# A change to a kernel

A Trainium2 kernel in raw Bass. Each change is traced through the code before it is run; then its result is given, and at the end why.

## The inputs

From the reference program:

~~~python
D_MODEL = 1024
BATCH = 1
SEQ = 128
DEPTH = 1
DEC_BATCH = 1
DEC_SEQ = 512
PAST_LEN = 128
GRID_W = 64
HEAD_DIM = 64
N_Q_HEADS = 8
N_KV_HEADS = 2
GROUP = N_Q_HEADS // N_KV_HEADS
ATTN_WIDTH = N_Q_HEADS * HEAD_DIM
KV_WIDTH = N_KV_HEADS * HEAD_DIM
RG_WIDTH = D_MODEL - ATTN_WIDTH
RG_BLOCKS = 8
RG_BLOCK = RG_WIDTH // RG_BLOCKS
CONV_W = 4
C_LRU = 8.0
N_EXPERTS = 16
CAP_FACTOR = 2
D_EXPERT = 1024
Q_BLOCK = 128
ROPE_THETA = 10000.0
NORM_EPS = 1e-6
ALPHA = (2.0 * DEPTH) ** 0.25
BETA = (8.0 * DEPTH) ** -0.25
IN_WIDTH = ATTN_WIDTH + 2 * KV_WIDTH + 2 * RG_WIDTH
kernel_name = "hybrid_gqa_rglru_ec_moe_diffusion_step"
_drawn_inputs = setup_inputs
def setup_inputs(seed: int = 0) -> dict:
    key = jax.random.key(seed)
    ks = jax.random.split(key, 32)
    nrm = lambda k, s, sc: jax.random.normal(k, s, jnp.float32) * sc
    D = D_MODEL
    u = jax.random.uniform(ks[15], (DEPTH, 2, RG_WIDTH), jnp.float32, 0.9, 0.999)
    s = u ** (1.0 / C_LRU)
    rg_lambda = jnp.log(s) - jnp.log1p(-s)
    return {
        'x_prompt': nrm(ks[0], (BATCH, SEQ, D), 1.0),
        'x_sample': nrm(ks[1], (DEC_BATCH, DEC_SEQ, D), 1.0),
        'cache_k': nrm(ks[2], (DEC_BATCH, DEPTH, PAST_LEN, N_KV_HEADS, HEAD_DIM), 1.0),
        'cache_v': nrm(ks[3], (DEC_BATCH, DEPTH, PAST_LEN, N_KV_HEADS, HEAD_DIM), 1.0),
        'state_h': nrm(ks[4], (DEC_BATCH, DEPTH, 2, RG_WIDTH), 0.5),
        'c': nrm(ks[5], (DEC_BATCH, D), 1.0),
        'c_ctx': nrm(ks[6], (D,), 1.0),
        'w_mod': nrm(ks[7], (DEPTH, D, 6 * D), D ** -0.5),
        'b_mod': nrm(ks[8], (DEPTH, 6 * D), 0.02),
        'w_in': nrm(ks[9], (DEPTH, D, IN_WIDTH), D ** -0.5),
        'q_norm_g': 1.0 + nrm(ks[10], (DEPTH, HEAD_DIM), 0.02),
        'k_norm_g': 1.0 + nrm(ks[11], (DEPTH, HEAD_DIM), 0.02),
        'conv_w': nrm(ks[12], (DEPTH, CONV_W, RG_WIDTH), CONV_W ** -0.5),
        'conv_b': nrm(ks[13], (DEPTH, RG_WIDTH), 0.02),
        'w_rg_a': nrm(ks[14], (DEPTH, 2, RG_BLOCKS, RG_BLOCK, RG_BLOCK), RG_BLOCK ** -0.5),
        'b_rg_a': nrm(ks[16], (DEPTH, 2, RG_WIDTH), 0.02),
        'w_rg_x': nrm(ks[17], (DEPTH, 2, RG_BLOCKS, RG_BLOCK, RG_BLOCK), RG_BLOCK ** -0.5),
        'b_rg_x': nrm(ks[18], (DEPTH, 2, RG_WIDTH), 0.02),
        'rg_lambda': rg_lambda,
        'w_out': nrm(ks[19], (DEPTH, D, D), BETA * D ** -0.5),
        'ln1_g': 1.0 + nrm(ks[20], (DEPTH, D), 0.02),
        'ln1_b': nrm(ks[21], (DEPTH, D), 0.02),
        'w_router': nrm(ks[22], (DEPTH, D, N_EXPERTS), D ** -0.5),
        'w_gate_up': nrm(ks[23], (DEPTH, N_EXPERTS, D, 2 * D_EXPERT), D ** -0.5),
        'w_down': nrm(ks[24], (DEPTH, N_EXPERTS, D_EXPERT, D), BETA * D_EXPERT ** -0.5),
        'ln2_g': 1.0 + nrm(ks[25], (DEPTH, D), 0.02),
        'ln2_b': nrm(ks[26], (DEPTH, D), 0.02),
    }
def setup_inputs(seed=0):
    import zlib
    import numpy as np
    out = dict(_drawn_inputs(seed))
    spreads = {}
    factors = {'cache_k': 7.295,
     'cache_v': 7.531,
     'q_norm_g': 8.0,
     'k_norm_g': 7.863,
     'b_rg_a': 21.993,
     'b_rg_x': 6.879,
     'ln2_b': 2.803}
    for name, (base, spread) in spreads.items():
        noise = np.random.default_rng([zlib.crc32(name.encode()), seed]).standard_normal(out[name].shape)
        drawn = base * np.exp(spread * noise) if base else spread * noise
        out[name] = __import__('jax').numpy.asarray(drawn.astype(out[name].dtype))
    for name, factor in factors.items():
        out[name] = (out[name] * factor).astype(out[name].dtype)
    return out
~~~

## The kernel

This version passes the check below. Parts that the changes do not touch are left out, as marked.

~~~python
from contextlib import ExitStack
import numpy as np
import concourse.bass as bass
from concourse import mybir
F32 = mybir.dt.float32
F32R = mybir.dt.float32r
U32 = mybir.dt.uint32
ALU = mybir.AluOpType
ACT = mybir.ActivationFunctionType
AX = mybir.AxisListType
P = 128
D = 1024
# ... lines 13 to 18 stand in the diff
HD, NQ, NKV = 64, 8, 2
QW, KVW = NQ * HD, NKV * HD
QKV = QW + 2 * KVW
RG = 512
RJ = RG // P
NE, CAP_S, CAP_P = 16, 64, 16
SL = CAP_S + CAP_P
# ... lines 26 to 28 left out
SCALE = HD ** -0.5
C_LRU = 8.0
MG = 33
GRID_W = 64
RING = 8
WR = 8
EB = 4
GU_PIECES = 8
E_PIECES = 3 * KC
# ... lines 38 to 45 stand in the diff
        _build(nc, ctx, t)
def _build(nc, ctx, t):
    def sem(name):
        return ctx.enter_context(nc.semaphore(name))
# ... lines 50 to 53 left out
    Dz = Cz + 20736
    Ez = Dz + 65536
    Fz = Ez + 40960
    assert Fz + 40960 <= nc.sbuf_usable_end
    small = [base]
    def at(name, shape, off, dt=F32):
        return nc.alloc_sbuf_tensor_at(name, shape, dt, offset=off)
# ... lines 61 to 71 left out
    iota_tok = consts[:, P + 256:P + 256 + NT]
    cols = tile("cols", [P, R_END])
# ... lines 74 to 94 left out
    idx_slot = tile("idx_slot", [SL, NE + 1])
# ... lines 96 to 102 left out
    topf = tile("topf", [NE, SL])
    ring = at("ring", [P, RING, 1024], Bz)
    xt = at("xt", [P, CH, D], Cz)
    XRW = 648
    xr = at("xr", [P, RJ, XRW], Cz)
# ... lines 108 to 113 stand in the diff
    thx = [at("thx0", [P, RJ, NT], Dz + 2 * B10), at("thx1", [P, RJ, NT], Ez + 2 * B10)]
    hst = [at("hst0", [P, RJ, NT], Dz + 3 * B10), at("hst1", [P, RJ, NT], Dz + 4 * B10)]
    b_row = at("b_row", [MG, D], Dz + 5 * B10)
    m_row = [at("m_row0", [MG, D], Dz + 5 * B10 + 4096), at("m_row1", [MG, D], Dz + 5 * B10 + 8192)]
    Hh = at("Hh", [P, KC, NT], Ez, F32R)
    Hl = at("Hl", [P, KC, NT], Ez + 20480, F32R)
# ... lines 120 to 137 left out
    h2T = at("h2T", [P, KC, P], Fz + 8192)
    G1 = [at("G1s", [P, D], Fz + 12288), at("G1p", [P, D], Fz + 16384)]
    ln1g = at("ln1g", [P, D], Fz + 20480)
    ln1b = at("ln1b", [P, D], Fz + 24576)
# ... lines 142 to 147 stand in the diff
    G2 = at("G2", [SL, D], Fz + 32768)
    ysc = at("ysc", [SL, D], Fz + 36864)
    o = Dz
    Xh, Xl, Yh, Yl, ST = [], [], [], [], []
# ... lines 152 to 165 left out
    PS = ctx.enter_context(nc.psum_tensor("PS", [P, 4096], F32))
    def bank(b, lo=0, hi=512, rows=P):
        return PS[0:rows, 512 * b + lo:512 * b + hi]
    rt_w = t["w_router"][0].rearrange("(k p) e -> p k e", p=P)
    w_mod_v = t["w_mod"][0].rearrange("(k p) (g n) -> p k g n", p=P, n=D)
    w_in_v = t["w_in"][0].rearrange("(k p) n -> p k n", p=P)
# ... lines 172 to 174 left out
    mods_dram = nc.dram_tensor("mods_scratch", (4, 2, D), F32, kind="Internal").ap()
    h2_dram = nc.dram_tensor("h2_scratch", (NT, D), F32, kind="Internal").ap()
    y_s = t["y_sample"][0].rearrange("(c p) d -> p c d", p=P)
    x_s = t["x_sample"][0].rearrange("(c p) d -> p c d", p=P)
# ... lines 179 to 184 stand in the diff
    mod_used, mrow_ok, mrow_t, modT_ok = sem("mod_used"), sem("mrow_ok"), sem("mrow_t"), sem("modT_ok")
    var_ok, rstd_ok, xn_ok = sem("var_ok"), sem("rstd_ok"), sem("xn_ok")
    h_t, hmod_ok, h_lo = sem("h_t"), sem("hmod_ok"), sem("h_lo")
    split_hi, split_lo, wa_used = sem("split_hi"), sem("split_lo"), sem("wa_used")
    q_ps, q_free, sq_ok, v_ok, ss_ok, rs_ok = sem("q_ps"), sem("q_free"), sem("sq_ok"), sem("v_ok"), sem("ss_ok"), sem("rs_ok")
    qr_ok, qk_t, qk_ok = sem("qr_ok"), sem("qk_t"), sem("qk_ok")
# ... lines 191 to 197 stand in the diff
    s_ps, nmax_ok, exp_ok, prob_ok, pt_ps, pt_ok, pv_ps, cat_hi, cat_lo = (
        sem("s_ps"), sem("nmax_ok"), sem("exp_ok"), sem("prob_ok"), sem("pt_ps"), sem("pt_ok"), sem("pv_ps"),
        sem("cat_hi"), sem("cat_lo"))
    out_ps, out_free, g1_in, var2_ok, rstd2_ok, norm_ok, x1_ok, acc_ok = (
        sem("out_ps"), sem("out_free"), sem("g1_in"), sem("var2_ok"), sem("rstd2_ok"), sem("norm_ok"), sem("x1_ok"),
        sem("acc_ok"))
    mod2_in, sc2_in, h_ok, h_out = sem("mod2_in"), sem("sc2_in"), sem("h_ok"), [sem("h_out0"), sem("h_out1")]
    x2_t, h2_ok, lg_ps, lmax_ok, lexp_ok, aff_ok, aff_t = (sem("x2_t"), sem("h2_ok"), sem("lg_ps"), sem("lmax_ok"),
                                                           sem("lexp_ok"), sem("aff_ok"), sem("aff_t"))
    top_ok, top_t, slot_ok = sem("top_ok"), sem("top_t"), sem("slot_ok")
    idx_ready, tok_ready = sem("idx_ready"), sem("tok_ready")
    gathered, x_t = [sem("gathered0"), sem("gathered1")], sem("x_t")
    g2_in, pre_ok, W_hi, W_lo, W_used = sem("g2_in"), sem("pre_ok"), sem("W_hi"), sem("W_lo"), sem("W_used")
    X_hi, X_lo, act_ok, hrow_ok, ht_ps, ht_hi, ht_lo = (
        sem("X_hi"), sem("X_lo"), sem("act_ok"), sem("hrow_ok"), sem("ht_ps"), sem("ht_hi"), sem("ht_lo"))
    y_ok, y_hi, y_lo, cb_ps, cb_free = sem("y_ok"), sem("y_hi"), sem("y_lo"), sem("cb_ps"), sem("cb_free")
    last_ps, last_add = sem("last_ps"), sem("last_add")
    ln2_in, var3_ok, rstd3_ok, norm3_ok, y_out, pool_out = (
        sem("ln2_in"), sem("var3_ok"), sem("rstd3_ok"), sem("norm3_ok"), sem("y_out"), sem("pool_out"))
    stored = sem("stored")
# ... lines 218 to 224 stand in the diff
        bm_rows = t["b_mod"][0].rearrange("(r p) -> r p", p=P)
        for r0, src in ((R_C, t["c"][0].rearrange("(r p) -> r p", p=P)),
# ... lines 227 to 234 left out
            sp.dma_start(ring[r0:r0 + src.shape[0], 7, 0:P], src).then_inc(rows_in, 16)
            if r0 == R_C:
                sp.dma_start(consts[:], t["consts"]).then_inc(const_in, 16)
        def stream(u, dst, src):
            v = u - 4
            if u == 3:
                sp.wait_ge(rows_t, 1)
            if v >= U_O:
# ... lines 243 to 250 stand in the diff
        def slots(u, w=1024):
# ... lines 252 to 269 stand in the diff
                    src = w_gu_v[e][:, 2 * (unit % 4):2 * (unit % 4) + 2, m, unit // 4, :]
                    dst = ring[:, 2 * (unit % 4):2 * (unit % 4) + 2, 512 * m:512 * m + 512]
                else:
                    src = w_dn_v[e][:, 2 * (unit - 8) + m, :]
# ... lines 274 to 280 stand in the diff
                sp.wait_ge(W_lo, i * BODY_PIECES + (2 * m + 2))
                expert_dma((m + 4) % 12, EB * i + (m + 4) // 12)
        for m in range(12 * EB - 4):
            sp.wait_ge(W_lo, (NE // EB - 1) * BODY_PIECES + 2 * m + 2)
            expert_dma((m + 4) % 12, NE - EB + (m + 4) // 12)
        for c in range(CH):
            sp.wait_ge(y_out, c + 1)
            sp.dma_start(y_s[:, c, :] if c < PC else t["y_prompt"][0], xt[:, c, :]).then_inc(stored, 16)
        sp.wait_ge(stored, 16 * CH)
    @block.gpsimd
    def _(pool):
        seq = [0]
        def link(ins):
            seq[0] += 1
            ins.then_inc(pool_seq, 1)
            pool.wait_ge(pool_seq, seq[0])
# ... lines 297 to 317 left out
        for g, w in ((0, t["w_rg_a"]), (1, t["w_rg_x"])):
            for h in range(2):
                for d in range(2):
                    pool.dma_start(BD[64 * h:64 * h + 64, 8 * g + 4 * d:8 * g + 4 * d + 4, 64 * h:64 * h + 64],
# ... lines 322 to 328 stand in the diff
                pool.dma_start(b_row[row:row + 1, :], t["b_mod"][:, (m + 2) * D:(m + 3) * D]).then_inc(brow_in, 16)
            pool.wait_ge(mod_row, m + 1)
            for s, row in ((0, 0), (1, 32)):
                pool.dma_start(mods_dram[m, s:s + 1, :], m_row[m % 2][row:row + 1, :]).then_inc(row_out[m % 2], 16)
        pool.wait_ge(h_done, 2)
        for d, col in ((0, NT - 1), (1, N_S)):
# ... lines 335 to 348 stand in the diff
            pool.dma_start(dst[:], src.partition_broadcast(P)).then_inc(done, 16)
        def rstds(c, done):
            link(pow_mhalf(rstd[:, c:c + 1], mv[:, c, 1:2], 1, 1.0))
            pool.tensor_scalar(nmr[:, c:c + 1], mv[:, c, 0:1], rstd[:, c:c + 1], -1.0, ALU.mult, ALU.mult).then_inc(done, 1)
# ... lines 353 to 355 left out
        for c in range(CH):
            pool.wait_ge(var2_ok, 2 * c + 1)
            rstds(c, rstd2_ok)
            if c == PC:
                pool.dma_start(sc2[1][:], mods_dram[2, 1].partition_broadcast(P)).then_inc(sc2_in, 16)
            if c:
                h_store(c - 1)
# ... lines 363 to 372 stand in the diff
            pool.tensor_copy(idx_now[b][:], idx_u[:, e]).then_inc(idx_ready, 1)
            pool.wait_ge(idx_ready, count)
# ... lines 375 to 377 left out
        def y_parts(b, count, e1):
            pool.wait_ge(y_ok, count)
            pool.tensor_copy(tok_now[:], idx_slot[:, e1]).then_inc(tok_ready, 1)
            pool.wait_ge(tok_ready, count)
            wait_taker()
            pool.tensor_scalar(ST[b][:], iota_tok[0:SL, :], tok_now[:], None, ALU.is_equal)
            pool.wait_ge(y_hi, count)
# ... lines 385 to 390 stand in the diff
                    pool.wait_ge(x_t, 2 * EB * i + 2 * b)
                    gather((b + 1) % 2, bass.ds(EB * i + (b + 1), 1), EB * i + (b + 2))
                else:
# ... lines 394 to 400 stand in the diff
        for c in range(CH):
            pool.wait_ge(var3_ok, c + 1)
# ... lines 403 to 405 left out
    def pt_evac(act, u):
# ... lines 407 to 410 left out
        if c < PC:
            act.activation(PT[:, :, c * P:(c + 1) * P], PS[:, 2048:2048 + NT].rearrange("p (k n) -> p k n", k=5),
                           ACT.Copy).then_inc(pt_ok, 1)
        else:
            act.activation(PTp[:], PS[:, 2048:2048 + P], ACT.Copy).then_inc(pt_ok, 1)
    def cat_evac(act, j):
        act.wait_ge(pv_ps, 2 * j + 2)
# ... lines 418 to 423 stand in the diff
        act.wait_ge(nb_ok, 1)
        act.wait_ge(ct_zero, 1)
# ... lines 426 to 442 stand in the diff
            if k >= 2:
                act.wait_ge(h_lo, k - 1)
            act.activation(hmod[k % 2][:, 0:N_S], bank(4 + 2 * (k % 2)), ACT.Identity,
# ... lines 446 to 452 stand in the diff
            act.activation(qT[:, :, o:o + P], bank(4).rearrange("p (j n) -> p j n", j=4), ACT.Copy)
            o = c * P if c < PC else N_S + PAST
            act.activation(kT[:, :, o:o + P], bank(5, 0, 256).rearrange("p (j n) -> p j n", j=2), ACT.Copy).then_inc(qk_ok, 1)
# ... lines 456 to 462 stand in the diff
                act.wait_ge(ss_ok, c)
            act.activation(sq[:, 0:QW], bank(b), ACT.Square)
            act.activation(sq[:, QW:QW + KVW], bank(b + 1, 0, KVW), ACT.Square).then_inc(sq_ok, 1)
            act.activation(V[:, c if c < PC else 5, :], bank(b + 1, KVW, 2 * KVW), ACT.Copy).then_inc(v_ok, 1)
# ... lines 467 to 469 left out
        act.wait_ge(pads_ok, 1)
        for j in range(8):
# ... lines 472 to 508 stand in the diff
            act.wait_ge(nmax_ok, u + 1)
            if u >= 3:
                act.wait_ge(pt_ps, u - 2)
            act.activation(prob[u % 3][:, 0:w], PS[:, 1024 * (u % 2):1024 * (u % 2) + w], ACT.Exp,
                           bias=nmax[:, u % 2:u % 2 + 1], scale=SCALE, accum_out=ssum[:, u % 2:u % 2 + 1]).then_inc(exp_ok, 1)
            if u >= 1:
# ... lines 515 to 524 stand in the diff
            return act.activation(dst, src, ACT.Identity, bias=nmr[:, c:c + 1], scale=rstd[:, c:c + 1])
        def h2_evac(c):
# ... lines 527 to 559 left out
        with act.Fori(0, NE // EB) as i:
            for b in range(EB):
                for q in range(E_PIECES):
# ... lines 563 to 576 left out
                    if q in T_STEP:
                        h = T_STEP.index(q)
                        act.wait_ge(ht_ps, 2 * EB * i + (2 * b + h + 1))
                        act.activation(HTh[:, 4 * h:4 * h + 4, :], bank(6, 0, 4 * SL).rearrange("p (k s) -> p k s", k=4),
                                       ACT.Copy).then_inc(ht_hi, 1)
# ... lines 582 to 586 left out
    def _(pe):
        def three(out, w, x, first, last):
            pe.matmul(out, w[0], x[0], start=first, stop=False)
            pe.matmul(out, w[1], x[0], start=False, stop=False)
            return pe.matmul(out, w[0], x[1], start=False, stop=last)
        pe.wait_ge(rows_in, 16 * 9)
# ... lines 593 to 599 stand in the diff
                for half in range(2):
                    last = pe.matmul(bank(b + half, rows=MG), cT[:, k, :],
                                     ring[:, k, 512 * half:512 * half + 512], start=(k == 0), stop=(k == KC - 1))
                last.then_inc(mod_used, 1)
# ... lines 604 to 635 left out
        for c in range(CH):
# ... lines 637 to 649 left out
            last.then_inc(q_ps, 1)
            if c >= 2:
                qk_transposes(c - 2)
        for j in range(8):
# ... lines 654 to 657 left out
            else:
                pe.wait_ge(r_ok, j - 1)
            for k in range(KC):
# ... lines 661 to 668 stand in the diff
            if j == 1:
                qk_transposes(CH - 1)
                pe.wait_ge(qk_ok, CH)
# ... lines 672 to 677 left out
        for n in range(16):
            d, g, j = n // 8, (n // 4) % 2, n % 4
            b = 2 * ((n + 1) % 2)
            if n < 2:
                pe.wait_ge(r_ok, 7 + n)
            else:
# ... lines 684 to 699 stand in the diff
            rows = slice(64 * (h % 2), 64 * (h % 2) + 64)
            j, g, b = h // 2, h // (NQ // NKV), 2 * (u % 2)
            if u >= 2:
                pe.wait_ge(exp_ok, u - 1)
            if c < PC:
                q = qT[rows, j, c * P:(c + 1) * P]
                pe.matmul(bank(b), q, kT[rows, g, 0:N_S], start=True, stop=True)
                pe.matmul(bank(b + 1, 0, PAST), q, kT[rows, g, N_S:N_S + PAST], start=True, stop=True).then_inc(s_ps, 1)
            else:
                pe.matmul(bank(b, 0, N_P), qT[rows, j, N_S:NT], kT[rows, g, N_S + PAST:N_S + PAST + N_P],
                          start=True, stop=True).then_inc(s_ps, 1)
# ... lines 711 to 717 stand in the diff
            for k in range(5):
                pe.matmul(PS[r0:r0 + 64, 3072:3584], V[:, k, g * HD:(g + 1) * HD], PT[:, k, :],
                          start=(k == 0), stop=(k == 4))
            pe.matmul(PS[r0:r0 + 64, 3584:3584 + N_P], V[:, 5, g * HD:(g + 1) * HD], PTp[:],
# ... lines 722 to 746 left out
        def logits(c):
            pe.wait_ge(h2_ok, c + 1)
            for k in range(KC):
# ... lines 750 to 756 stand in the diff
            if c >= 2:
                pe.wait_ge(out_free, c - 1)
            for k in range(KC):
                if c == 0:
                    pe.wait_ge(split_lo, 16 + k + 1)
# ... lines 762 to 773 left out
        pe.wait_ge(aff_ok, 1)
        for c in range(CH):
# ... lines 776 to 781 stand in the diff
        def x_transposes(b, h, count):
            if h == 0:
# ... lines 784 to 792 left out
        for half in range(2):
            last = pe.matmul(bank(4 + half, rows=SL), ST[2][:, 0:SL], ST[2][:, 0:512], start=True, stop=True)
        last.then_inc(W_used, WR)
        def combine(out, n, pair):
            c, half = n // 2, n % 2
            for b in pair:
                lhs = ST[b][:, c * P:(c + 1) * P]
                pe.matmul(out, lhs, Yh[b][:, 512 * half:512 * half + 512], start=(b == pair[0]), stop=False)
                last = pe.matmul(out, lhs, Yl[b][:, 512 * half:512 * half + 512], start=False, stop=(b == pair[1]))
            return last
        with pe.Fori(0, NE // EB) as i:
            for b in range(EB):
                for q in range(E_PIECES):
# ... lines 806 to 842 left out
                    if r >= 0 and r % CB_EVERY == 0 and r // CB_EVERY < 10:
                        g = r // CB_EVERY
                        if g == 0:
# ... lines 846 to 859 stand in the diff
    def _(dve):
        seq = [0]
        def link(ins):
            seq[0] += 1
            ins.then_inc(dve_seq, 1)
            dve.wait_ge(dve_seq, seq[0])
# ... lines 866 to 890 left out
        dve.tensor_scalar(nsp[:, 0, :], acc, -1.0, None, ALU.mult).then_inc(nsp_ok, 1)
        dve.wait_ge(rstd_ok, 1)
        for c in range(CH):
            dve.tensor_scalar(xt[:, c, :], xt[:, c, :], mv[:, c, 0:1], rstd[:, c:c + 1],
                              ALU.subtract, ALU.mult).then_inc(xn_ok, 1)
        def mod_cols(g, b, w, plus):
            dve.wait_ge(mrow_t, g + 1)
            src = bank(b, 0, MG * KC).rearrange("p (k m) -> p k m", m=MG)
            for s_ in range(2):
# ... lines 900 to 916 stand in the diff
        dve.memset(xr[:, :, 646:648], 0.0).then_inc(pads_ok, 1)
# ... lines 918 to 921 left out
        for c in range(CH):
            b = 2 * (c % 2)
            dve.wait_ge(sq_ok, c + 1)
            dve.tensor_reduce(ssq[:, c % 2, :], heads(sq[:], 10), AX.X, ALU.add).then_inc(ss_ok, 1)
# ... lines 926 to 931 left out
            last = dve.tensor_tensor(heads(qn[:, QW:640], 2), heads(bank(b + 1, 0, KVW), 2),
# ... lines 933 to 935 left out
            dst = qn if c < PC else qr[c % 2]
# ... lines 937 to 942 left out
            if c < PC:
# ... lines 944 to 952 left out
                dve.tensor_tensor(t1, x1, cs(1), ALU.mult)
                link(dve.tensor_tensor(t2, x2, cs(0), ALU.mult))
                link(dve.tensor_tensor(y2, t1, t2, ALU.add))
            dve.tensor_copy(kd[c % 2][:].rearrange("p (g h d) -> p g h d", g=2, h=2),
# ... lines 957 to 963 stand in the diff
            dve.wait_ge(r_ok, j + 1)
            for o0, i0, w in ((0, 0, N_S), (N_S, 516, N_P)):
                def tap(m):
                    return xr[:, j, i0 + m:i0 + m + w]
# ... lines 968 to 970 left out
                for m in (1, 2):
                    link(dve.scalar_tensor_tensor(out, tap(m), cw[m], out, ALU.mult, ALU.add))
                last = dve.scalar_tensor_tensor(out, tap(3), cw[3], out, ALU.mult, ALU.add)
            last.then_inc(xc_ok, 1)
# ... lines 975 to 996 stand in the diff
                h0 = cols[:, R_H0 + 4 * d + j:R_H0 + 4 * d + j + 1]
                for o0, w, init in ((0, N_S, h0), (N_S, N_P, 0.0)):
                    a_, b_, h_ = (x_[:, j, o0:o0 + w] for x_ in (gate_r[d], gate_i[d], hst[d]))
                    if d:
                        a_, b_, h_ = a_[:, ::-1], b_[:, ::-1], h_[:, ::-1]
                    last = dve.tensor_tensor_scan(h_, a_, b_, init, ALU.mult, ALU.add)
# ... lines 1003 to 1013 stand in the diff
        for u in range(NQ * CH + 1):
            h, c = u // CH, u % CH
            if u < NQ * CH:
                w = NT if c < PC else N_P
# ... lines 1018 to 1021 left out
                dve.tensor_scalar(nmax[:, u % 2:u % 2 + 1], smax[:, u % 2:u % 2 + 1], -SCALE, None, ALU.mult).then_inc(nmax_ok, 1)
            if u:
                v = u - 1
                w = NT if v % CH < PC else N_P
                dve.wait_ge(exp_ok, u)
                link(dve.reciprocal(rsum[:, v % 2:v % 2 + 1], ssum[:, v % 2:v % 2 + 1]))
                dve.tensor_scalar(prob[v % 3][:, 0:w], prob[v % 3][:, 0:w], rsum[:, v % 2:v % 2 + 1], None,
# ... lines 1029 to 1039 stand in the diff
            dve.wait_ge(out_ps, c + 1)
            if c >= 2:
                dve.wait_ge(x2_t, c - 1)
                dve.wait_ge(h_out[c % 2], 16 * (c // 2))
            dve.tensor_tensor(h2[c % 2][:], PS[:, 1024 * (c % 2):1024 * (c % 2) + 1024], G1[0 if c < PC else 1][:],
                              ALU.mult).then_inc(out_free, 1)
            dve.wait_ge(x_again[c], 16)
            dve.wait_ge(out_free, c + 1)
# ... lines 1048 to 1092 left out
        dve.tensor_scalar(topf[:, CAP_S:SL], topi[:, CAP_S:SL], float(N_S), None, ALU.add).then_inc(top_ok, 1)
        dve.wait_ge(top_t, 1)
        dve.memset(idx_slot[:, 0:1], -1.0)
        dve.memset(g_slot[:, 0:1], 0.0)
        dve.tensor_copy(idx_u[:, 0:NE], bank(7, 0, NE, rows=SL))
# ... lines 1098 to 1103 stand in the diff
        def x_lo(b, h, count):
            dve.wait_ge(X_hi, count)
            dve.tensor_tensor(Xl[b][:, 4 * h:4 * h + 4, :], bank(6, 0, 4 * SL).rearrange("p (k s) -> p k s", k=4),
                              Xh[b][:, 4 * h:4 * h + 4, :].bitcast(F32), ALU.subtract).then_inc(X_lo, 1)
        def y_evac(count, e1, used):
            dve.wait_ge(W_used, used)
            dve.wait_ge(y_lo, count)
            dve.scalar_tensor_tensor(ysc[:], PS[0:SL, 2048:3072], g_slot[:, e1], G2[:], ALU.mult, ALU.mult).then_inc(y_ok, 1)
# ... lines 1112 to 1117 left out
        with dve.Fori(0, NE // EB) as i:
            for b in range(EB):
                for q in range(E_PIECES):
# ... lines 1121 to 1129 left out
                    if q in A_STEP:
                        h = A_STEP.index(q)
                        dve.wait_ge(act_ok, 2 * EB * i + (2 * b + h + 1))
                        dve.tensor_tensor(hrow[:], gate_act[:], bank(2 * h + 1, rows=SL), ALU.mult).then_inc(hrow_ok, 1)
                    if q in T_STEP:
                        h = T_STEP.index(q)
                        dve.wait_ge(ht_hi, 2 * EB * i + (2 * b + h + 1))
                        dve.tensor_tensor(HTl[:, 4 * h:4 * h + 4, :], bank(6, 0, 4 * SL).rearrange("p (k s) -> p k s", k=4),
                                          HTh[:, 4 * h:4 * h + 4, :].bitcast(F32), ALU.subtract).then_inc(ht_lo, 1)
                    p, r = n // 48, n % 48 - CB_START - CB_LAG
                    if r >= 0 and r % CB_EVERY == 0 and r // CB_EVERY < 10:
                        g = r // CB_EVERY
                        dve.wait_ge(cb_ps, 20 * i + (10 * p + g + 1))
# ... lines 1143 to 1148 stand in the diff
                b = 1024 * (c % 4)
                dve.wait_ge(last_ps, c + 1)
                dve.tensor_tensor(x, x, PS[:, b:b + 1024], ALU.add).then_inc(last_add, 1)
# ... lines 1152 to 1190 left out
~~~

## The check

Each version is built for the chip and then run in the instruction-level simulator with its race detector on. The run must end, and the outputs must be finite and agree with the reference within bounds. A version can fail by a data race, a semaphore race, a deadlock, NaN or inf, wrong values, a read of memory that it has not written, or a refusal by the build. The simulator fills memory that was never written with NaN and refuses most reads of bytes that still belong to an earlier tile.

## Change 1, to the kernel above

~~~diff
--- before.py
+++ after.py
@@ -13,6 +13,7 @@
 KC = D // P
 N_S, N_P = 512, 128
 NT = N_S + N_P
+HN = NT // 2
 CH = NT // P
 PC = CH - 1
 PAST = 128
@@ -38,8 +39,9 @@
 BODY_PIECES = EB * E_PIECES
 X_STEP, A_STEP, T_STEP, Y_STEP = (7, 11), (12, 20), (16, 22), 4
 PX_STEP, PT_STEP = (2, 6), (11, 18)
+RG_UNITS, W_UNITS = (5, 6, 7, 8), tuple(range(12, 36, 3))
 CB_START, CB_EVERY, CB_LAG = 7, 4, 4
-UNITS_A = (16 + 8 + 8 + 32 + 8) // 2
+UNITS_A = (16 + 8 + 24 + 8 + 8) // 2
 R_C, R_CTX, R_BM, R_CW, R_CB, R_BA, R_BX, R_LAM, R_H0, R_END = 0, 8, 16, 64, 80, 84, 92, 100, 108, 116
 def build(nc, t):
     with ExitStack() as ctx:
@@ -108,6 +110,7 @@
     gel = at("gel", [P, RJ, NT], Cz + 4 * RJ * XRW)
     WAh = at("WAh", [P, KC, 1024], Dz, F32R)
     WAl = at("WAl", [P, KC, 1024], Dz + 32768, F32R)
+    w_qkv = at("w_qkv", [P, KC, 1024], Dz + 32768)
     B10 = 4 * RJ * NT
     gate_r = [at("gate_r0", [P, RJ, NT], Dz), at("gate_r1", [P, RJ, NT], Ez)]
     gate_i = [at("gate_i0", [P, RJ, NT], Dz + B10), at("gate_i1", [P, RJ, NT], Ez + B10)]
@@ -142,6 +145,8 @@
     sc2 = [at("sc2s", [P, D], Fz + 28672), at("sc2p", [P, D], Fz + 12288)]
     sh2 = [at("sh2s", [P, D], Fz + 32768), at("sh2p", [P, D], Fz + 36864)]
     affw = at("affw", [NE, NT], Ez)
+    b5_row = at("b5_row", [MG, D], Fz + 36864)
+    m5_row = at("m5_row", [MG, D], Fz + 32768)
     Xg = [at("Xg0", [SL, D], Ez), at("Xg1", [SL, D], Ez + 4096)]
     Wl = at("Wl", [P, WR, 1024], Ez + 8192, F32R)
     Wh = at("Wh", [P, WR, 1024], Fz, F32R)
@@ -179,6 +184,7 @@
     rows_in, const_in, misc_in = sem("rows_in"), sem("const_in"), sem("misc_in")
     x_in = [sem(f"x_in{c}") for c in range(CH)]
     x_again = [sem(f"x_again{c}") for c in range(CH)]
+    w_qkv_in = [sem(f"w_qkv_in{m}") for m in range(4)]
     landed = [sem(f"landed{s}") for s in range(RING // 2)]
     cache_in = sem("cache_in")
     rows_t, ct_zero, ct_ok = sem("rows_t"), sem("ct_zero"), sem("ct_ok")
@@ -191,7 +197,7 @@
     r_ps, r_ok, pads_ok, xc_ok = sem("r_ps"), sem("r_ok"), sem("pads_ok"), sem("xc_ok")
     bd_zero, bd_in, g_ps, g_ok, th_ok, om_ok, sqr_ok = (sem("bd_zero"), sem("bd_in"), sem("g_ps"), sem("g_ok"), sem("th_ok"),
                                                          sem("om_ok"), sem("sqr_ok"))
-    rg_ok, h_done = sem("rg_ok"), sem("h_done")
+    rg_sum, rg_hi, rg_ok, h_done = sem("rg_sum"), sem("rg_hi"), sem("rg_ok"), sem("h_done")
     lam_e, nsp_ok, nb_ok = sem("lam_e"), sem("nsp_ok"), sem("nb_ok")
     brow_in, mod_row = sem("brow_in"), sem("mod_row")
     row_out = [sem("row_out0"), sem("row_out1")]
@@ -218,7 +224,7 @@
     dve_seq, pool_seq, hout = sem("dve_seq"), sem("pool_seq"), sem("hout")
     def landed_wait(eng, unit):
         eng.wait_ge(landed[unit % 4], 16 * (unit // 4 + 1))
-    U_Q, U_R, U_MB, U_O = 8, 12, 16, 32
+    U_R, U_MB, U_O, U_G = 8, 12, 24, 28
     block = ctx.enter_context(nc.Block())
     @block.sync
     def _(sp):
@@ -243,8 +249,8 @@
                 sp.wait_ge(split_lo, 16 + 2 * (v - U_O + 1))
             elif v >= U_MB:
                 sp.wait_ge(mod_used, 16 + 2 * (v - U_MB + 1))
-            elif v >= U_Q:
-                sp.wait_ge(split_lo, 2 * (v - U_Q + 1))
+            elif v >= U_R:
+                sp.wait_ge(split_lo, 8 + 2 * (v - U_R + 1))
             elif v >= 0:
                 sp.wait_ge(mod_used, 2 * (v + 1))
             sp.dma_start(dst, src).then_inc(landed[u % 4], 16)
@@ -252,18 +258,20 @@
             return ring[:, 2 * (u % 4):2 * (u % 4) + 2, 0:w]
         for u in range(8):
             stream(u, slots(u), w_mod_v[:, 2 * (u % 4):2 * (u % 4) + 2, u // 4, :])
-        for m in range(4):
-            stream(U_Q + m, slots(U_Q + m, QKV), w_in_v[:, 2 * m:2 * m + 2, 0:QKV])
-            if m == 0:
+            if u == 3:
+                for m in range(4):
+                    sp.dma_start(w_qkv[:, 2 * m:2 * m + 2, 0:QKV], w_in_v[:, 2 * m:2 * m + 2, 0:QKV]).then_inc(w_qkv_in[m], 16)
                 sp.dma_start(gqk[:, 0, :], t["q_norm_g"][0].partition_broadcast(P)).then_inc(misc_in, 16)
                 sp.dma_start(gqk[:, 1, :], t["k_norm_g"][0].partition_broadcast(P)).then_inc(misc_in, 16)
                 sp.dma_start(w_rt[:], rt_w).then_inc(misc_in, 16)
         for m in range(4):
             stream(U_R + m, slots(U_R + m), w_in_v[:, 2 * m:2 * m + 2, QKV:QKV + 2 * RG])
-        for m in range(16):
+        for m in range(12):
             stream(U_MB + m, slots(U_MB + m), w_mod_v[:, 2 * (m % 4):2 * (m % 4) + 2, 2 + m // 4, :])
         for m in range(4):
             stream(U_O + m, slots(U_O + m), w_out_v[:, 2 * m:2 * m + 2, :])
+        for m in range(4):
+            stream(U_G + m, slots(U_G + m), w_mod_v[:, 2 * m:2 * m + 2, 5, :])
         def expert_dma(unit, e):
             for m in range(2):
                 if unit < 8:
@@ -274,7 +282,7 @@
                     dst = ring[:, 2 * (unit % 4) + m, :]
                 sp.dma_start(dst, src).then_inc(landed[unit % 4], 16)
         for m in range(4):
-            sp.wait_ge(split_lo, 16 + 2 * (m + 1))
+            sp.wait_ge(mod_used, 40 + 2 * (m + 1))
             expert_dma(m, 0)
         with sp.Fori(0, NE // EB - 1) as i:
             for m in range(12 * EB):
@@ -322,7 +330,7 @@
                                    w[0, d, h::2].rearrange("j i o -> i j o")).then_inc(bd_in, 16)
         pool.wait_ge(r_ps, 8)
         link(pool.memset(b_row[:], 0.0))
-        for m in range(4):
+        for m in range(3):
             if m:
                 pool.wait_ge(mod_row, m)
             for row in (0, 32):
@@ -335,14 +343,17 @@
             pool.dma_start(t["new_h"][0, 0, d].rearrange("(j p) -> p j", p=P), hst_out[:, d, :],
                            allow_slow_non_contiguous=True
                            ).then_inc(hout, 16)
-        pool.wait_ge(rg_ok, 1)
+        link(pool.tensor_tensor(hst[0][:], hst[0][:], hst[1][:], ALU.add))
+        pool.wait_ge(r_ok, 8)
+        link(pool.tensor_tensor(hst[0][:], hst[0][:], gel[:], ALU.mult))
+        pool.memset(wait_scr[:], 0.0).then_inc(rg_sum, 1)
         for c in range(CH):
             src = x_s[:, c, :] if c < PC else t["x_prompt"][0]
             pool.dma_start(xt[:, c, :], src).then_inc(x_again[c], 16)
         pool.wait_ge(cat_lo, 4)
         pool.wait_ge(cat_hi, 4)
         pool.wait_ge(row_out[0], 64)
-        pool.wait_ge(row_out[1], 64)
+        pool.wait_ge(row_out[1], 32)
         for dst, src in ((G1[0], mods_dram[0, 0]), (ln1g, t["ln1_g"][0]), (ln1b, t["ln1_b"][0]), (sc2[0], mods_dram[2, 0]),
                          (sh2[0], mods_dram[1, 0]), (G1[1], mods_dram[0, 1]), (sh2[1], mods_dram[1, 1])):
             done = mod2_in if dst in (sc2[0], sh2[0], G1[1], sh2[1]) else g1_in
@@ -363,10 +374,11 @@
             pool.wait_ge(var2_ok, 2 * c + 2)
             rstds(c, rstd2_ok)
         h_store(CH - 1)
-        pool.dma_start(G2[0:CAP_S, :], mods_dram[3, 0].partition_broadcast(CAP_S)).then_inc(g2_in, 16)
         pool.wait_ge(h_out[0], 48)
         pool.wait_ge(h_out[1], 32)
-        pool.dma_start(G2[CAP_S:SL, :], mods_dram[3, 1].partition_broadcast(CAP_P)).then_inc(g2_in, 16)
+        link(pool.memset(b5_row[:], 0.0))
+        for row in (0, 32):
+            pool.dma_start(b5_row[row:row + 1, :], t["b_mod"][:, 5 * D:6 * D]).then_inc(brow_in, 16)
         def wait_taker():
             pool.tensor_tensor(wait_scr[:], mhalf[:, 0:1], mhalf[:, 0:1], ALU.mult)
         def gather(b, e, count):
@@ -385,6 +397,12 @@
             pool.tensor_tensor(Yl[b][:], ysc[:], Yh[b][:].bitcast(F32), ALU.subtract).then_inc(y_lo, 1)
         pool.wait_ge(slot_ok, 1)
         gather(0, slice(0, 1), 1)
+        pool.wait_ge(mod_row, 4)
+        for s, row in ((0, 0), (1, 32)):
+            pool.dma_start(mods_dram[3, s:s + 1, :], m5_row[row:row + 1, :]).then_inc(row_out[1], 16)
+        pool.wait_ge(row_out[1], 64)
+        pool.dma_start(G2[0:CAP_S, :], mods_dram[3, 0].partition_broadcast(CAP_S)).then_inc(g2_in, 16)
+        pool.dma_start(G2[CAP_S:SL, :], mods_dram[3, 1].partition_broadcast(CAP_P)).then_inc(g2_in, 16)
         with pool.Fori(0, NE // EB) as i:
             for b in range(EB):
                 if b:
@@ -394,7 +412,6 @@
                     pool.wait_ge(x_t, 2 * EB * i + 1)
                     gather(1, bass.ds(EB * i + 1, 1), EB * i + 2)
                 y_parts((b - 1) % EB, EB * i + (b + 1), bass.ds(EB * i + b, 1))
-        y_parts(EB - 1, NE + 1, slice(NE, NE + 1))
         pool.wait_ge(x_t, 2 * NE + 2)
         pool.dma_start(ln2g[:], t["ln2_g"][0].partition_broadcast(P)).then_inc(ln2_in, 16)
         pool.dma_start(ln2b[:], t["ln2_b"][0].partition_broadcast(P)).then_inc(ln2_in, 16)
@@ -418,6 +435,7 @@
         act.activation(Hh[:, j, :], PS[:, 3072:3072 + NT], ACT.Copy).then_inc(cat_hi, 1)
     @block.scalar
     def _(act):
+        act.wait_ge(rows_in, 16 * 9)
         for c in range(CH):
             src = x_s[:, c, :] if c < PC else t["x_prompt"][0]
             act.dma_start(xt[:, c, :], src).then_inc(x_in[c], 16)
@@ -426,17 +444,14 @@
         act.activation(cT[:, :, 0], cols[:, R_C:R_C + 8], ACT.Silu).then_inc(ct_ok, 1)
         act.activation(cT[:, :, 32], cols[:, R_CTX:R_CTX + 8], ACT.Silu).then_inc(ct_ok, 1)
         act.activation(nsp[:, 2, :], lscr[:, 0, :], ACT.Exp, scale=-1.0).then_inc(lam_e, 1)
+        def split_w(n, src, w):
+            act.activation(WAh[:, n % 8, 0:w], src[:, n % 8, 0:w], ACT.Copy).then_inc(split_hi, 1)
+        for k in range(KC):
+            act.wait_ge(w_qkv_in[k // 2], 16)
+            split_w(k, w_qkv, QKV)
         for g in range(2):
             act.wait_ge(mod_used, KC * (g + 1))
             act.activation(m_rowA[g][:], PS[0:MG, 1024 * g:1024 * g + 1024], ACT.Copy).then_inc(mrow_ok, 1)
-        def split_w(n, w):
-            u = (U_Q + n // 2) if n < 16 else (U_O + (n - 16) // 2)
-            landed_wait(act, u)
-            if 8 <= n < 15:
-                act.wait_ge(wa_used, n - 7)
-            if n == 15:
-                act.wait_ge(q_ps, CH)
-            act.activation(WAh[:, n % 8, 0:w], ring[:, n % 8, 0:w], ACT.Copy).then_inc(split_hi, 1)
         act.wait_ge(modT_ok, 2)
         for k in range(KC):
             act.wait_ge(h_t, k + 1)
@@ -446,7 +461,6 @@
                            bias=modT[:, 0, 0, k:k + 1], scale=modT[:, 1, 0, k:k + 1])
             act.activation(hmod[k % 2][:, N_S:NT], bank(5 + 2 * (k % 2), 0, N_P), ACT.Identity,
                            bias=modT[:, 0, 1, k:k + 1], scale=modT[:, 1, 1, k:k + 1]).then_inc(hmod_ok, 1)
-            split_w(k, QKV)
         def qk_evac(c):
             act.wait_ge(qk_t, c + 1)
             o = c * P if c < PC else N_S
@@ -456,7 +470,12 @@
         for c in range(CH):
             if c == CH - 1:
                 for n in range(8, 16):
-                    split_w(n, 1024)
+                    landed_wait(act, U_R + (n - 8) // 2)
+                    if n < 15:
+                        act.wait_ge(wa_used, n - 7)
+                    else:
+                        act.wait_ge(q_ps, CH)
+                    split_w(n, ring, 1024)
             act.wait_ge(q_ps, c + 1)
             b = 2 * (c % 2)
             if c >= 1:
@@ -472,37 +491,37 @@
             act.wait_ge(r_ps, j + 1)
             b = 2 * ((j + 1) % 2)
             if j < RJ:
-                act.activation(xr[:, j, 2:2 + N_S], bank(b), ACT.Copy)
-                act.activation(xr[:, j, 518:518 + N_P], bank(b + 1, 0, N_P), ACT.Copy).then_inc(r_ok, 1)
+                act.activation(xr[:, j, 2:2 + HN], bank(b, 0, HN), ACT.Copy)
+                act.activation(xr[:, j, 2 + HN:2 + N_S], bank(b + 1, 0, N_S - HN), ACT.Copy)
+                act.activation(xr[:, j, 518:518 + N_P], bank(b + 1, N_S - HN, HN), ACT.Copy).then_inc(r_ok, 1)
             else:
-                act.activation(gel[:, j - RJ, 0:N_S], bank(b), ACT.Gelu_apprx_tanh)
-                act.activation(gel[:, j - RJ, N_S:NT], bank(b + 1, 0, N_P), ACT.Gelu_apprx_tanh).then_inc(r_ok, 1)
+                act.activation(gel[:, j - RJ, 0:HN], bank(b, 0, HN), ACT.Gelu_apprx_tanh)
+                act.activation(gel[:, j - RJ, HN:NT], bank(b + 1, 0, HN), ACT.Gelu_apprx_tanh).then_inc(r_ok, 1)
             if j == 1:
                 qk_evac(CH - 1)
                 act.wait_ge(qk_t, CH + 1)
                 act.activation(kT[:, :, N_S:N_S + PAST], bank(5, 0, 256).rearrange("p (j n) -> p j n", j=2),
                                ACT.Copy).then_inc(qk_ok, 1)
-        for n in range(16):
-            d, g, j = n // 8, (n // 4) % 2, n % 4
-            act.wait_ge(g_ps, n + 1)
-            b = 2 * ((n + 1) % 2)
-            dst = (gate_r if g == 0 else gate_i)[d]
-            bias = cols[:, (R_BA if g == 0 else R_BX) + 4 * d + j:(R_BA if g == 0 else R_BX) + 4 * d + j + 1]
-            act.activation(dst[:, j, 0:N_S], bank(b), ACT.Sigmoid, bias=bias)
-            act.activation(dst[:, j, N_S:NT], bank(b + 1, 0, N_P), ACT.Sigmoid, bias=bias).then_inc(g_ok, 1)
-        act.wait_ge(nsp_ok, 1)
-        act.wait_ge(g_ok, 16)
         for d in range(2):
+            for n in range(8 * d, 8 * d + 8):
+                g, j = (n // 4) % 2, n % 4
+                act.wait_ge(g_ps, n + 1)
+                b = 2 * ((n + 1) % 2)
+                dst = (gate_r if g == 0 else gate_i)[d]
+                col = (R_BA if g == 0 else R_BX) + 4 * d + j
+                act.activation(dst[:, j, 0:N_S], bank(b), ACT.Sigmoid, bias=cols[:, col:col + 1])
+                act.activation(dst[:, j, N_S:NT], bank(b + 1, 0, N_P), ACT.Sigmoid, bias=cols[:, col:col + 1]).then_inc(g_ok, 1)
+            act.wait_ge(nsp_ok, 1)
+            act.wait_ge(g_ok, 8 * d + 4)
             for j in range(RJ):
                 act.activation(thx[d][:, j, :], gate_r[d][:, j, :], ACT.Tanh, scale=nsp[:, 1, 4 * d + j:4 * d + j + 1])
             for j in range(RJ):
                 last = act.activation(gate_r[d][:, j, :], gate_r[d][:, j, :], ACT.Exp,
                                       scale=nsp[:, 0, 4 * d + j:4 * d + j + 1])
             last.then_inc(th_ok, 1)
-        for d in range(2):
             act.wait_ge(om_ok, d + 1)
             act.activation(thx[d][:], thx[d][:], ACT.Sqrt).then_inc(sqr_ok, 1)
-        act.wait_ge(rg_ok, 1)
+        act.wait_ge(h_done, 2)
         for u in range(NQ * CH):
             h, c = u // CH, u % CH
             w = NT if c < PC else N_P
@@ -515,10 +534,16 @@
                 pt_evac(act, u - 1)
             if c == 2 and h % 2 == 0 and h >= 2:
                 cat_evac(act, h // 2 - 1)
-            if c == 2:
-                n = 16 + h
-                landed_wait(act, U_O + h // 2)
-                act.activation(WAh[:, h, :], ring[:, h, :], ACT.Copy).then_inc(split_hi, 1)
+            if u in RG_UNITS:
+                j = RG_UNITS.index(u)
+                act.wait_ge(rg_sum, 1)
+                act.activation(Hh[:, 4 + j, :], hst[0][:, j, :], ACT.Copy).then_inc(rg_hi, 1)
+            if u in W_UNITS:
+                k = W_UNITS.index(u)
+                if k == 0:
+                    act.wait_ge(rg_ok, RJ)
+                landed_wait(act, U_O + k // 2)
+                split_w(16 + k, ring, 1024)
         pt_evac(act, NQ * CH - 1)
         cat_evac(act, 3)
         def norm(dst, src, c):
@@ -593,7 +618,7 @@
         pe.wait_ge(const_in, 16)
         pe.transpose(bank(7, 0, R_END), ring[0:R_END, 7, 0:P], ident[0:R_END, 0:R_END]).then_inc(rows_t, 1)
         def mod_group(g, u0):
-            b = [0, 2, 4, 6, 4, 6][g]
+            b = [0, 2, 4, 6, 4, 0][g]
             for k in range(KC):
                 if k % 2 == 0:
                     landed_wait(pe, u0 + k // 2)
@@ -661,8 +686,8 @@
                 if j == 0:
                     pe.wait_ge(split_lo, 8 + k + 1)
                 w = (WAh[:, k, j * P:(j + 1) * P], WAl[:, k, j * P:(j + 1) * P])
-                three(bank(b), w, (Hh[:, k, 0:N_S], Hl[:, k, 0:N_S]), k == 0, k == KC - 1)
-                last = three(bank(b + 1, 0, N_P), w, (Hh[:, k, N_S:NT], Hl[:, k, N_S:NT]), k == 0, k == KC - 1)
+                three(bank(b, 0, HN), w, (Hh[:, k, 0:HN], Hl[:, k, 0:HN]), k == 0, k == KC - 1)
+                last = three(bank(b + 1, 0, HN), w, (Hh[:, k, HN:NT], Hl[:, k, HN:NT]), k == 0, k == KC - 1)
             last.then_inc(r_ps, 1)
             if j == 0:
                 qk_transposes(CH - 2)
@@ -684,16 +709,15 @@
                 pe.wait_ge(g_ok, n - 1)
             if n < 4:
                 pe.wait_ge(xc_ok, j + 1)
+            if n == 8:
+                pe.wait_ge(qk_ok, CH + 1)
+                mod_group(2, U_MB)
             w = BD[:, 8 * g + 4 * d + j, :]
             pe.matmul(bank(b), w, XC[:, j, 0:N_S], start=True, stop=True)
             pe.matmul(bank(b + 1, 0, N_P), w, XC[:, j, N_S:NT], start=True, stop=True).then_inc(g_ps, 1)
-        pe.wait_ge(qk_ok, CH + 1)
-        mod_group(2, U_MB)
         mod_group(3, U_MB + 4)
         pe.wait_ge(mod_row, 1)
         mod_group(4, U_MB + 8)
-        pe.wait_ge(mod_row, 2)
-        mod_group(5, U_MB + 12)
         pe.wait_ge(g_ok, 16)
         def scores(u):
             h, c = u // CH, u % CH
@@ -711,7 +735,7 @@
         def values(h):
             pe.wait_ge(pt_ok, (h + 1) * CH)
             if h == 0:
-                pe.wait_ge(mod_row, 4)
+                pe.wait_ge(mod_row, 2)
             elif h % 2 == 0:
                 pe.wait_ge(cat_lo, h // 2)
             g, r0 = h // (NQ // NKV), 64 * (h % 2)
@@ -750,7 +774,7 @@
                 last = pe.matmul(bank(6, c * NE, (c + 1) * NE), h2T[:, k, :], w_rt[:, k, :], start=(k == 0), stop=(k == KC - 1))
             last.then_inc(lg_ps, 1)
         pe.wait_ge(cat_lo, 4)
-        pe.wait_ge(rg_ok, 1)
+        pe.wait_ge(rg_ok, RJ)
         pe.wait_ge(misc_in, 48)
         for c in range(CH):
             b = 2 * (c % 2)
@@ -776,6 +800,8 @@
             out = PS[0:NE, 3584 + c * P:3584 + (c + 1) * P] if c < PC else PS[0:NE, 3072 + 256:3072 + 384]
             last = pe.transpose(out, aff[:, c, :], ident)
         last.then_inc(aff_t, 1)
+        pe.wait_ge(out_free, CH)
+        mod_group(5, U_G)
         pe.wait_ge(top_ok, 1)
         pe.transpose(bank(7, 0, NE, rows=SL), topf[:], ident[0:NE, 0:NE])
         pe.transpose(bank(7, 16, 16 + NE, rows=SL), topv[:], ident[0:NE, 0:NE]).then_inc(top_t, 1)
@@ -846,14 +872,24 @@
                             pe.wait_ge(y_lo, EB * i + (2 * p + 2))
                         pe.wait_ge(cb_free, 20 * i + (10 * p + g + 1))
                         combine(bank(7), g, (2, 3) if p == 0 else (0, 1)).then_inc(cb_ps, 1)
+        pe.wait_ge(hrow_ok, 2 * NE + 2)
+        def combine_one(n, b):
+            c, half = n // 2, n % 2
+            lhs = ST[b][:, c * P:(c + 1) * P]
+            pe.matmul(bank(n % 8), lhs, Yh[b][:, 512 * half:512 * half + 512], start=(b == 2), stop=False)
+            return pe.matmul(bank(n % 8), lhs, Yl[b][:, 512 * half:512 * half + 512], start=False, stop=(b == 3))
+        pe.wait_ge(y_lo, NE + 1)
+        for n in range(4):
+            combine_one(n, 2)
         pe.wait_ge(y_lo, NE + 2)
-        pe.wait_ge(hrow_ok, 2 * NE + 2)
         pe.wait_ge(cb_free, 20 * (NE // EB) + 1)
         pe.wait_ge(X_lo, 2 * NE + 2)
         for n in range(2 * CH):
             if n == 8:
                 pe.wait_ge(last_add, 1)
-            last = combine(bank(n % 8), n, (2, 3))
+            if n >= 4:
+                combine_one(n, 2)
+            last = combine_one(n, 3)
             if n % 2:
                 last.then_inc(last_ps, 1)
     @block.vector
@@ -900,17 +936,18 @@
                 last = dve.scalar_tensor_tensor(modT[:, w, s_, :], src[:, :, 32 * s_], plus,
                                                 cols[:, R_BM + 8 * g:R_BM + 8 * g + 8], ALU.add, ALU.add)
             last.then_inc(modT_ok, 1)
+        def split_lo_w(n, src, w):
+            dve.wait_ge(split_hi, n + 1)
+            dve.tensor_tensor(WAl[:, n % 8, 0:w], src[:, n % 8, 0:w], WAh[:, n % 8, 0:w].bitcast(F32),
+                              ALU.subtract).then_inc(split_lo, 1)
+        for k in range(KC):
+            split_lo_w(k, w_qkv, QKV)
         mod_cols(0, 4, 0, 0.0)
         mod_cols(1, 5, 1, 1.0)
-        def split_lo_w(n, w):
-            dve.wait_ge(split_hi, n + 1)
-            dve.tensor_tensor(WAl[:, n % 8, 0:w], ring[:, n % 8, 0:w], WAh[:, n % 8, 0:w].bitcast(F32),
-                              ALU.subtract).then_inc(split_lo, 1)
         for k in range(KC):
             dve.wait_ge(hmod_ok, k + 1)
             link(dve.tensor_copy(Hh[:, k, :], hmod[k % 2][:]))
             dve.tensor_tensor(Hl[:, k, :], hmod[k % 2][:], Hh[:, k, :].bitcast(F32), ALU.subtract).then_inc(h_lo, 1)
-            split_lo_w(k, QKV)
         dve.wait_ge(h_t, KC)
         dve.memset(xr[:, :, 0:2], 0.0)
         dve.memset(xr[:, :, 514:518], 0.0)
@@ -957,7 +994,7 @@
                             heads(qr[c % 2][:, QW:640], 2).unsqueeze(2).broadcast_to([P, 2, 2, HD])).then_inc(qr_ok, 1)
             if c == CH - 2:
                 for n in range(8, 16):
-                    split_lo_w(n, 1024)
+                    split_lo_w(n, ring, 1024)
         dve.wait_ge(qk_t, CH + 1)
         dve.wait_ge(pool_out, 32)
         for j in range(RJ):
@@ -975,22 +1012,19 @@
         def mod_row_sum(m):
             dve.wait_ge(mod_used, KC * (m + 3))
             dve.wait_ge(brow_in, 32 * (m + 1))
-            if m >= 2:
-                dve.wait_ge(row_out[m % 2], 32)
-            dve.scalar_tensor_tensor(m_row[m % 2][:], PS[0:MG, 2048 + 1024 * (m % 2):3072 + 1024 * (m % 2)],
-                                     1.0 if m == 2 else 0.0, b_row[:], ALU.add, ALU.add).then_inc(mod_row, 1)
+            if m == 2:
+                dve.wait_ge(row_out[0], 32)
+            out, bias, b = [(m_row[0], b_row, 2048), (m_row[1], b_row, 3072), (m_row[0], b_row, 2048), (m5_row, b5_row, 0)][m]
+            dve.scalar_tensor_tensor(out[:], PS[0:MG, b:b + 1024], 1.0 if m == 2 else 0.0, bias[:],
+                                     ALU.add, ALU.add).then_inc(mod_row, 1)
         dve.wait_ge(xc_ok, RJ)
         for d in range(2):
             dve.wait_ge(g_ok, 8 * (d + 1))
             link(dve.tensor_tensor(gate_i[d][:], gate_i[d][:], XC[:], ALU.mult))
-        for d in range(2):
             dve.wait_ge(th_ok, d + 1)
             link(dve.tensor_tensor(hst[d][:], gate_r[d][:], gate_r[d][:], ALU.mult))
             dve.scalar_tensor_tensor(thx[d][:].rearrange("p j n -> p (j n)"), hst[d][:].rearrange("p j n -> p (j n)"), 1.0,
                                      thx[d][:].rearrange("p j n -> p (j n)"), ALU.add, ALU.mult).then_inc(om_ok, 1)
-        mod_row_sum(0)
-        for d in range(2):
-            mod_row_sum(1 + d)
             dve.wait_ge(sqr_ok, d + 1)
             link(dve.tensor_tensor(gate_i[d][:], thx[d][:], gate_i[d][:], ALU.mult))
             for j in range(RJ):
@@ -1003,11 +1037,8 @@
             link(last)
             col = NT - 1 if d == 0 else N_S
             dve.tensor_copy(hst_out[:, d, :], hst[d][:, :, col]).then_inc(h_done, 1)
-        link(dve.tensor_tensor(hst[0][:], hst[0][:], hst[1][:], ALU.add))
-        link(dve.tensor_tensor(hst[0][:], hst[0][:], gel[:], ALU.mult))
-        link(dve.tensor_copy(Hh[:, 4:8, :], hst[0][:]))
-        dve.tensor_tensor(Hl[:, 4:8, :], hst[0][:], Hh[:, 4:8, :].bitcast(F32), ALU.subtract).then_inc(rg_ok, 1)
-        mod_row_sum(3)
+            mod_row_sum(d)
+        mod_row_sum(2)
         def cat_lo_evac(j):
             dve.wait_ge(cat_hi, j + 1)
             dve.tensor_tensor(Hl[:, j, :], PS[:, 3072:3072 + NT], Hh[:, j, :].bitcast(F32), ALU.subtract).then_inc(cat_lo, 1)
@@ -1029,11 +1060,14 @@
                                   ALU.mult).then_inc(prob_ok, 1)
             if u < NQ * CH and c == 3 and h % 2 == 0 and h >= 2:
                 cat_lo_evac(h // 2 - 1)
-            if u < NQ * CH and c == 3:
-                dve.wait_ge(split_hi, 16 + h + 1)
+            if u in RG_UNITS:
+                j = RG_UNITS.index(u)
+                dve.wait_ge(rg_hi, j + 1)
+                dve.tensor_tensor(Hl[:, 4 + j, :], hst[0][:, j, :], Hh[:, 4 + j, :].bitcast(F32), ALU.subtract).then_inc(rg_ok, 1)
+            if u - 1 in W_UNITS:
                 dve.wait_ge(row_out[0], 64)
-                dve.wait_ge(row_out[1], 64)
-                dve.tensor_tensor(WAl[:, h, :], ring[:, h, :], WAh[:, h, :].bitcast(F32), ALU.subtract).then_inc(split_lo, 1)
+                dve.wait_ge(row_out[1], 32)
+                split_lo_w(16 + W_UNITS.index(u - 1), ring, 1024)
         cat_lo_evac(3)
         def residual(c):
             x = xt[:, c, :]
@@ -1098,6 +1132,7 @@
         dve.tensor_copy(idx_u[:, NE:NE + 1], bank(7, 0, 1, rows=SL))
         dve.tensor_copy(idx_slot[:, 1:NE + 1], bank(7, 0, NE, rows=SL))
         dve.tensor_copy(g_slot[:, 1:NE + 1], bank(7, 16, 16 + NE, rows=SL)).then_inc(slot_ok, 1)
+        mod_row_sum(3)
         dve.memset(Yh[2][:].bitcast(F32), 0.0).then_inc(cb_free, 1)
         dve.memset(Yl[2][:].bitcast(F32), 0.0).then_inc(y_lo, 1)
         dve.memset(ST[2][:].bitcast(F32), 0.0).then_inc(pre_ok, 1)
@@ -1143,6 +1178,9 @@
                         dst = xt[:, g // 2, 512 * (g % 2):512 * (g % 2) + 512]
                         dve.tensor_tensor(dst, dst, bank(7), ALU.add).then_inc(cb_free, 1)
         y_evac(NE + 1, slice(NE, NE + 1), NE * E_PIECES + WR)
+        dve.tensor_scalar(ST[3][:], iota_tok[0:SL, :], idx_slot[:, NE:NE + 1], None, ALU.is_equal)
+        dve.wait_ge(y_hi, NE + 1)
+        dve.tensor_tensor(Yl[3][:], ysc[:], Yh[3][:].bitcast(F32), ALU.subtract).then_inc(y_lo, 1)
         for c in range(CH + 1):
             if c < CH:
                 x = xt[:, c, :]
~~~

### Trace

1. Hunks in order.
   - Constants: `HN = 320`, `RG_UNITS`, `W_UNITS` (12, 15, ..., 33), `UNITS_A` from 36 to 32.
   - Tiles: `w_qkv` on `WAl`'s bytes; `b5_row` at Fz+36864, `m5_row` at Fz+32768. Semaphores: `w_qkv_in`, `rg_sum`, `rg_hi`.
   - SP: the unit map becomes U_R 8, U_MB 12, U_O 24, U_G 28; QKV weights leave the ring.
   - Pool: three modulation rows before attention and the fourth later; the hst sum and gel product; the last `y_parts` is dropped.
   - ACT: QKV split moved early; 320/320 evacuation; gates per direction; `Hh[:, 4:8]` and the w_out split inside attention.
   - PE: 320-wide r matmuls, `mod_group` moves, `mod_group(5)` on banks 0 and 1, a split final combine.
   - DVE: the matching splits and gate order, `mod_row_sum(3)` after the slots, the last ST and Yl.

2. Ring reuse, with `v = u - 4`. Units 8..11 wait `mod_used` 10..16. Units 12..15 wait `split_lo` 8+2..8+8 = 10..16, which follows the eight QKV splits. Units 16..27 wait `mod_used` 18..40, and groups 2, 3 and 4 bring 16 to 40. Units 28..31 wait `split_lo` 18..24. Expert units wait `mod_used` 42..48, which group 5 supplies. There are 32 units, or eight per `landed` semaphore, matching `UNITS_A = 64 // 2`. Closed.

3. `w_qkv` shares `WAl`. ACT reads it into `WAh` and increments `split_hi`; DVE waits `split_hi >= n + 1`, then subtracts in place at identical element addresses. Each piece has its own `w_qkv_in`, waited at 16. SP issues these DMAs after `rows_t`, so ACT's early split needs nothing that ACT itself posts later. Could PE read `Hl` before it is written, now that `split_lo` precedes `h_lo`? The QKV matmul lines 637-649 are left out, as is the placement of `m_rowA` and `hmod`; no printed line shows a fault there.

4. The r matmuls write banks b and b+1, columns 0:320, for tokens 0:320 and 320:640. Evacuation: xr 2:322 from b; xr 322:514 from b+1, 0:192; xr 518:646 from b+1, 192:320. The widths are 320, 192 and 128, each correct. gel takes 0:320 and 320:640. Each output stays inside one 512-word bank, as the Trainium skill's PSUM page requires.

5. Gates per direction. ACT d=0 runs n=0..7, waits `g_ok` 4 (gate_r is n=0..3), then tanh and exp, `th_ok` 1, and waits `om_ok` 1. DVE waits `g_ok` 8, multiplies gate_i, waits `th_ok` 1 and posts `om_ok`; Sqrt and the scan follow. Is there a cycle with PE? At n=8 PE runs `mod_group(2)`, needing `qk_ok` 6 and landed weights, neither of which depends on this DVE pass. DVE's `mod_row_sum(0)` needs `mod_used` 24, from that group. `mod_group(4)` reuses banks 4 and 5 after `mod_row` 1. For d=1, `g_ok` 12 and 16 come from the remaining eight. No cycle.

6. Modulation rows. `brow_in` stands at 32, 64, 96 for m=0..2. `m_row[0]` is rewritten for m=2 after `row_out[0]` 32; its final count is 64 and `row_out[1]` is 32, the values awaited. Banks 6 and 7 go to `values(0)` after `mod_row` 2, so `mod_row_sum(1)` has read them. Banks 4 and 5 go to probability transposes, whose `prob_ok` increments come after `mod_row_sum(2)` on DVE's strict FIFO. Closed.

7. Pool's hst work waits `h_done` 2, links the add, then links the gel product before `rg_sum`. The links matter because the Trainium skill's GPSIMD page says consecutive Pool instructions are no barrier between cores. The xt reload overwrites xr and gel (xt is 20480 bytes at Cz): Pool's gel read is already waited and DVE's xr reads precede `h_done`.

8. Attention insertions. At u=5 ACT has `nmax_ok` 6 from DVE, runs exp, then `pt_evac(4)`, which rests on `prob_ok` 5. DVE posts that before waiting `rg_hi` 1. The order is acyclic through u=8. At u=12 ACT waits `rg_ok` 4, posted by DVE's u=5..8, and copies w_out into `WAh`; DVE subtracts at u=13. WAh piece 7 covers Dz+28672..32767, overlapping hst0, which `rg_ok` has retired. WAl covers hst1 (Pool's read precedes `rg_sum`) and the row buffers (row_out 64 and 32 awaited, DVE sums in order). The last trip is ACT u=33, DVE u=34, inside 41.

9. `Hh[:, 4:8]` overlaps gate_i1 and `Hl[:, 0:4]` overlaps thx1; both are dead after `h_done` 2. The out matmuls wait `rg_ok` 4 and `split_lo` 17..24.

10. Group 5. Banks 0 and 1 are free at `out_free` 5. `b5_row` sits on sh2p and `m5_row` on sh2s: Pool waits `h_out` 48 and 32 first, so all h stores are complete. The memset is linked before the row DMAs; `brow_in` reaches 128, the count awaited. DVE writes `m5_row`, `mod_row` 4 releases the two stores, `row_out[1]` 64 is awaited, and only then is G2 loaded over it. Can an expert matmul overwrite banks 0 and 1 before DVE reads them? Those matmuls need an X low part, which DVE makes after `mod_row_sum(3)` in its queue.

11. Final expert. Loop slots are 3, 0, 1, 2, so slot 2 ends with expert 14 and slot 3 takes expert 15. The `y_lo` preload is 1, making 17 after the loop; PE's early half waits 17 and uses slot 2 only. DVE's `y_evac(17)` waits the last `W_used`, so older PE reads of slot 3 are finished. DVE writes `ST[3]` from `idx_slot[:, 16:17]`, the column holding expert 15, waits `y_hi` 17, writes `Yl[3]`, and lifts `y_lo` to 18. That increment follows DVE's wait at 17, so it cannot substitute for Pool's.

12. PE accumulation: `start` is on the first slot-2 matmul, `stop` on the last slot-3 matmul. Banks 0..3 hold four open groups, one per bank. `hrow_ok` 34 comes first, so gate and up reads there are done. Banks 4..7 wait `y_lo` 18, `cb_free` 81 and `X_lo` 34. For n=8, 9 `last_add` 1 precedes the restart of banks 0 and 1. Closed.

13. Dropping Pool's last `y_parts` lets the ln2 loads start sooner. Their addresses are left out; `x_t` 34 is still awaited.

14. The printed counts and overlays all close. The riskiest new access is `m5_row` and G2 on sh2s, closed by `h_out` and `row_out[1]` 64. Residual doubt rests on left-out lines about `h_lo` and early Dz use. The forecast is a pass.

Verdict before the run: it passes the check (chance of passing: 77 in 100).

### Result

The version passed the check.

## Why change 1 passed

A near version failed with a data race:

~~~text
RaceCondition: Single-core race (core 0)
READ(ST2_156) without proper synchronization with prior op WRITE(ST2_156) which is Pool instruction #221, but this READ is only synchronized with Pool instructions through #216.
Prior Instruction I-1335 :  PL TensorScalarPtr out=[dt.float32r@ST2_156_set:[[640, 80], [1, 640]]] in=[dt.float32@consts_49_set+384:[[1024, 80], [1, 640]], dt.float32@tok_now_76_set:[[1, 80], [1, 1]]] op0=AluOpType.is_equal reverse0=False op1=AluOpType.bypass reverse1=False apply_transpose=False is_tensor_scalar_addr=False is_scalar_tensor_tensor=False is_tensor_tensor_scan=False negate_second_output=False 
[cut]
~~~

From that version to this one:

~~~diff
--- before.py
+++ after.py
@@ -879,4 +879,5 @@
             pe.matmul(bank(n % 8), lhs, Yh[b][:, 512 * half:512 * half + 512], start=(b == 2), stop=False)
             return pe.matmul(bank(n % 8), lhs, Yl[b][:, 512 * half:512 * half + 512], start=False, stop=(b == 3))
+        pe.wait_ge(y_lo, NE + 1)
         for n in range(4):
             combine_one(n, 2)
~~~

The tightest place is PE's early half of the last combine. `combine_one(n, 2)` reads `ST[2]`, `Yh[2]` and `Yl[2]` while Pool may still be in its final `y_parts`. That call (i=3, b=3) fills slot 2: Pool writes `ST[b]` with no increment of its own, waits `y_hi`, then writes `Yl[b]` and increments `y_lo`. DVE's preload gives 1 and Pool's sixteen loop calls give 16, so `pe.wait_ge(y_lo, NE + 1)` waits for 17, Pool's last increment.

ST precedes Yl on Pool. Both cover the same 80 partitions from partition 0, and the GPSIMD page has an instruction complete only when all eight cores are done, so the count covers ST too.

The near version lacks exactly this line: after the loop its first four combines wait only on `hrow_ok`, and the loop's own last `y_lo` wait, `EB * i + (2 * p + 2)`, reaches only 16. The message names the read of `ST2_156` against Pool #221, an `is_equal` write from `tok_now`, which is the `ST[b]` line; PE was synchronized only through #216. The later `y_lo` wait at `NE + 2` comes after those reads.

The rule, from message and code: with no drain or barrier between, a read of what another engine's compute instruction wrote needs a wait on a count posted by that instruction or by a later compute instruction of its engine, directly or through a chain of waits. A chip run of the near version is not run.

The trace in hindsight. Step 11 decided it: "The `y_lo` preload is 1, making 17 after the loop". Recounted, 1 + 16 = 17, and DVE's own 18th comes only after its wait at 17. The step names the wait but does not say that it covers the unsignalled `ST[2]` write; the near run shows that it must. Step 7's reason for the links does not apply to the add and the product: the page's hazard needs a core that reads partitions another core wrote, and both instructions run over the same 128 partitions. Its conclusion stands. Steps 3 and 13 rest on left-out lines and say so; steps 10 and 11 also lean on unprinted PE lines, for the `X_lo` wait before the expert matmuls and the placing of `W_used`. The pass settles, for the simulator, the doubt in step 14 about `h_lo` and early Dz use.

To carry over. When the last trip of a combine is split so that part of it runs earlier, check that the early part has its own wait, and count whether that wait's value covers every operand's last writer, including writes that carry no increment.
